# A change to a kernel

A Trainium2 kernel in raw Bass. Each change is traced through the code before it is run; then its result is given, and at the end why.

## The inputs

From the reference program:

~~~python
D_MODEL = 1024
BATCH = 1
SEQ = 512
DEPTH = 1
DEC_BATCH = 1
DEC_SEQ = 32
PAST_LEN = 1024
CHUNK = 64
EPS = 1e-6
H_A = 8
Q_LORA = 384
KV_LORA = 256
NOPE = 64
ROPE = 32
V_A = 64
ROPE_THETA = 10000.0
Q_BLOCK = 128
MLA_SCALE = (NOPE + ROPE) ** -0.5
H_B = 8
DH_B = 64
BAND_PREV = 8
BAND = (BAND_PREV + 1) * CHUNK
WINDOW_B = BAND_PREV * CHUNK
REL_CLIP = 256
BAND_SCALE = DH_B ** -0.5
PEER_HEADS = 8
N_KEYS = 128
N_EXPERTS = N_KEYS * N_KEYS
D_KEY = 256
TOPK = 16
PEER_BLOCK = 128
PLE_DIM = 256
IN_SPLITS = (Q_LORA, KV_LORA, ROPE, H_B * DH_B, H_B * DH_B, H_B * DH_B, D_MODEL, D_MODEL)
IN_COLS = sum(IN_SPLITS)
kernel_name = "hybrid_mla_band_peer_stream_step"
_drawn_inputs = setup_inputs
def setup_inputs(seed: int = 0) -> dict:
    key = jax.random.key(seed)
    ks = iter(jax.random.split(key, 40))
    nrm = lambda shape, s=1.0: jax.random.normal(next(ks), shape, jnp.float32) * s
    gain = lambda shape: 1.0 + nrm(shape, 0.05)
    wb = min(WINDOW_B, PAST_LEN)
    return {
        "x_prompt": nrm((BATCH, SEQ, D_MODEL)),
        "x_sample": nrm((DEC_BATCH, DEC_SEQ, D_MODEL)),
        "cache_latent": nrm((DEPTH, DEC_BATCH, PAST_LEN, KV_LORA)),
        "cache_krope": nrm((DEPTH, DEC_BATCH, PAST_LEN, ROPE)),
        "cache_band_k": nrm((DEPTH, DEC_BATCH, wb, H_B, DH_B)),
        "cache_band_v": nrm((DEPTH, DEC_BATCH, wb, H_B, DH_B)),
        "p_prompt": nrm((DEPTH, BATCH, SEQ, PLE_DIM)),
        "p_sample": nrm((DEPTH, DEC_BATCH, DEC_SEQ, PLE_DIM)),
        "g_mix": gain((DEPTH, D_MODEL)),
        "w_in": nrm((DEPTH, D_MODEL, IN_COLS), D_MODEL ** -0.5),
        "g_q_lora": gain((DEPTH, Q_LORA)),
        "g_kv_lora": gain((DEPTH, KV_LORA)),
        "w_uq": nrm((DEPTH, Q_LORA, H_A * (NOPE + ROPE)), Q_LORA ** -0.5),
        "w_uk": nrm((DEPTH, KV_LORA, H_A, NOPE), KV_LORA ** -0.5),
        "w_uv": nrm((DEPTH, KV_LORA, H_A, V_A), KV_LORA ** -0.5),
        "rel_bias": nrm((DEPTH, H_B, 2 * REL_CLIP + 1), 0.1),
        "w_a_proj": nrm((DEPTH, H_A * V_A, D_MODEL), (H_A * V_A) ** -0.5),
        "w_b_proj": nrm((DEPTH, H_B * DH_B, D_MODEL), (H_B * DH_B) ** -0.5),
        "w_out": nrm((DEPTH, D_MODEL, D_MODEL), D_MODEL ** -0.5),
        "g_ffn": gain((DEPTH, D_MODEL)),
        "w_query": nrm((DEPTH, D_MODEL, PEER_HEADS * D_KEY), D_MODEL ** -0.5),
        "sub_keys": nrm((DEPTH, PEER_HEADS, 2, N_KEYS, D_KEY // 2), (D_KEY // 2) ** -0.5),
        "expert_u": nrm((DEPTH, N_EXPERTS, D_MODEL), D_MODEL ** -0.5),
        "expert_v": nrm((DEPTH, N_EXPERTS, D_MODEL), 0.5),
        "g_ple": gain((DEPTH, D_MODEL)),
        "w_ple_gate": nrm((DEPTH, D_MODEL, D_MODEL), D_MODEL ** -0.5),
        "w_ple_proj": nrm((DEPTH, PLE_DIM, D_MODEL), PLE_DIM ** -0.5),
        "g_final": gain((D_MODEL,)),
    }
def setup_inputs(seed=0):
    import zlib
    import numpy as np
    out = dict(_drawn_inputs(seed))
    spreads = {}
    factors = {'g_q_lora': 4.268, 'rel_bias': 3.13, 'g_ple': 6.317}
    for name, (base, spread) in spreads.items():
        noise = np.random.default_rng([zlib.crc32(name.encode()), seed]).standard_normal(out[name].shape)
        drawn = base * np.exp(spread * noise) if base else spread * noise
        out[name] = __import__('jax').numpy.asarray(drawn.astype(out[name].dtype))
    for name, factor in factors.items():
        out[name] = (out[name] * factor).astype(out[name].dtype)
    return out
~~~

## The kernel

This version passes the check below. Parts that the changes do not touch are left out, as marked.

~~~python
from contextlib import ExitStack
import numpy as np
# ... lines 3 to 8 stand in the diff
AXX = mybir.AxisListType.X
AXXY = mybir.AxisListType.XY
P = 128
D = 1024
KD = D // P
SEQ, SAMP, PAST = 512, 32, 1024
T = SEQ + SAMP
H2 = T // 2
# ... lines 17 to 24 left out
MLA3 = MLAK // 3
NEG = -1e30
REMOVED = -3e38
EPS = 1e-6
QT = SEQ // P
TT = QT + 1
# ... lines 31 to 38 stand in the diff
G_MIX, G_FFN, G_PLE, G_FIN, G_Q, G_KV, G_END = 0, 8, 16, 24, 32, 35, 37
def tensor_wait(nc, k, pe, sem, value):
    pe.wait_ge(sem, value)
    nc.tensor.matmul(k.ps[:, 7, 511:512], k.const[:, C_ONES:C_ONES + P], k.const[:, C_ONES:C_ONES + 1],
                     start=True, stop=True)
def rows_of(tile):
    return P if tile < QT else SAMP
class Core:
    pass
def named_semaphores(nc, ctx, prefix, names):
    return [ctx.enter_context(nc.semaphore(f"{prefix}_{n}")) for n in names.split()]
def rms_norm(nc, k, name, sems, use, base, src, dst, chunks, gain, store=None, stores=0):
    squared, summed, rooted, inverted, normed, stored = sems
    with nc.Block(name) as block:
        @block.scalar
        def _(act):
            for c in range(chunks):
                if c >= 2:
                    act.wait_ge(summed, base + c - 1)
                nc.scalar.activation(k.square[:, c % 2, :], src(c), ACT.Square).then_inc(squared, 1)
            act.wait_ge(summed, base + chunks)
            nc.scalar.activation(k.rstd[:, :].rearrange("p (h t) -> p h t", h=2), k.ps[:, 0:2, 0:H2], ACT.Sqrt,
                                 bias=k.const[:, C_EPS:C_EPS + 1], scale=1.0 / (chunks * P)).then_inc(rooted, 1)
        @block.tensor
        def _(pe):
            for c in range(chunks):
                pe.wait_ge(squared, base + c + 1)
                for h in range(2):
                    last = nc.tensor.matmul(k.ps[:, h, 0:H2], k.const[:, C_ONES:C_ONES + P],
                                            k.square[:, c % 2, h * H2:(h + 1) * H2],
                                            start=c == 0, stop=c == chunks - 1)
                last.then_inc(summed, 1)
        @block.vector
        def _(dve):
            dve.wait_ge(rooted, use + 1)
            nc.vector.reciprocal(k.rstd[:, :], k.rstd[:, :]).then_inc(inverted, 1)
            dve.wait_ge(inverted, use + 1)
            for c in range(chunks):
                nc.vector.scalar_tensor_tensor(out=dst(c), in0=src(c), scalar=k.gain[:, gain + c:gain + c + 1],
                                               in1=k.rstd[:, :], op0=ALU.mult, op1=ALU.mult).then_inc(normed, 1)
        if store is not None:
            @block.sync
            def _(sp):
                sp.wait_ge(normed, base + chunks)
                for out, tile in store:
                    sp.dma_start(out, tile).then_inc(stored, 16)
                sp.wait_ge(stored, 16 * (stores + len(store)))
def accumulate(nc, out, pairs):
    n = len(pairs)
    for j, (lhs, rhs) in enumerate(pairs):
        last = nc.tensor.matmul(out, lhs, rhs, start=j == 0, stop=j == n - 1)
    return last
def load_inputs(nc, k, d):
    with nc.Block("load") as block, nc.semaphore("load_done") as loaded:
        @block.sync
        def _(sp):
            sp.dma_start(k.xT[:, :, :], d["xT"]).then_inc(loaded, 16)
            sp.dma_start(k.const[:, :], d["consts"]).then_inc(loaded, 16)
            sp.dma_start(k.gain[:, :], d["gains"]).then_inc(loaded, 16)
            sp.wait_ge(loaded, 48)
def latent_projection(nc, k, d, a):
    blocks = NQ + NC + 1
    with ExitStack() as ctx:
        w = ctx.enter_context(nc.sbuf_tensor("w_small", [P, 2, KD, P], F32))
        w0_in, w1_in, product, bank_free = named_semaphores(nc, ctx, "lp", "w0_in w1_in product bank_free")
        w_in = [w0_in, w1_in]
        with nc.Block("latent_projection") as block:
            @block.sync
            def _(sp):
                for s in range(2):
                    sp.dma_start(w[:, s], d["w_small"][s]).then_inc(w_in[s], 16)
                with sp.Fori(0, blocks // 2 - 1) as i:
                    for s in range(2):
                        sp.wait_ge(product, i * 4 + 2 * s + 2)
                        sp.dma_start(w[:, s], d["w_small"][bass.ds(i * 2 + (s + 2), 1)].rearrange("o p k m -> p (o k) m")
                                     ).then_inc(w_in[s], 16)
            @block.tensor
            def _(pe):
                pe.sem_inc(bank_free, 4)
                with pe.Fori(0, blocks // 2) as i:
                    for s in range(2):
                        pe.wait_ge(w_in[s], i * 16 + 16)
                        for h in range(2):
                            u = 2 * s + h
                            pe.wait_ge(bank_free, i * 4 + u + 1)
                            accumulate(nc, k.ps[:, u, 0:H2],
                                       [(w[:, s, c, :], k.hT[:, c, h * H2:(h + 1) * H2]) for c in range(KD)]
                                       ).then_inc(product, 1)
            @block.scalar
            def _(act):
                with act.Fori(0, blocks // 2) as i:
                    for s in range(2):
                        for h in range(2):
                            u = 2 * s + h
                            act.wait_ge(product, i * 4 + u + 1)
                            nc.scalar.activation(a.proj[:, bass.ds(i * 2 + s, 1), h * H2:(h + 1) * H2],
                                                 k.ps[:, u:u + 1, 0:H2], ACT.Copy).then_inc(bank_free, 1)
def rotary_key(nc, k, d, a):
    with ExitStack() as ctx:
        loaded, turned, summed, copied, flipped, kept, stored = named_semaphores(
            nc, ctx, "rk", "loaded turned summed copied flipped kept stored")
        with nc.Block("rotary_key") as block:
            @block.sync
            def _(sp):
# ... lines 143 to 147 left out
                sp.wait_ge(copied, 2)
                sp.dma_start(d["o_krope"], a.kdup[0:ROPE, :]).then_inc(stored, 16)
                sp.wait_ge(stored, 16)
            @block.vector
            def _(dve):
                dve.wait_ge(loaded, 64)
                nc.vector.tensor_tensor(a.turn[0:NOPE, :], a.proj[0:NOPE, NQ + NC, :], a.rope[0:NOPE, :],
                                        ALU.mult).then_inc(turned, 1)
                for c in range(NC):
                    nc.vector.tensor_copy(a.keyS[:, c, PAST:MLAK], a.proj[:, NQ + c, SEQ:T])
                dve.wait_ge(copied, 2)
                nc.vector.tensor_copy(a.kdupS[NOPE:P, PAST:MLAK], a.kdup[NOPE:P, SEQ:T]).then_inc(kept, 1)
# ... lines 160 to 173 left out
            def _(act):
                for h in range(2):
                    act.wait_ge(summed, h + 1)
                    nc.scalar.activation(a.kdup[:, h * H2:(h + 1) * H2], k.ps[:, h, 0:H2],
                                         ACT.Copy).then_inc(copied, 1)
                for t in range(TT):
# ... lines 180 to 182 left out
                    nc.scalar.activation(out, k.ps[0:r, 2 + t, 0:KVL], ACT.Copy).then_inc(kept, 1)
class Softmax:
    def __init__(self, nc, k, sems, band, sample_keys):
        self.nc, self.k, self.band, self.sample_keys = nc, k, band, sample_keys
        (self.scored, self.biased, self.peaked, self.exped, self.scaled, self.turned, self.probT, self.mixed,
         self.kept, self.inv_done) = sems
    def rows(self, u):
# ... lines 190 to 288 left out
def softmax_buffers(nc, k, ctx, keys, band):
# ... lines 290 to 292 left out
    k.peak, k.rawpeak, k.total, k.inverse = (
        ctx.enter_context(nc.sbuf_tensor(f"{p}_{n}", [P, 2], F32)) for n in ("peak", "rawpeak", "total", "inverse"))
# ... lines 295 to 298 left out
def band_attention(nc, k, d, a):
    with ExitStack() as ctx:
# ... lines 301 to 307 left out
        wq_in, wk_in, wv_in, cache_in, bias_in, projected, in_sbuf, stored, moved = named_semaphores(
# ... lines 309 to 417 left out
            def _(dve):
                with dve.Fori(0, PAIRS) as p:
                    dve.wait_ge(bias_in, p * 32 + 32)
                    sm.vector(dve, p)
def latent_attention(nc, k, d, a):
    with ExitStack() as ctx:
# ... lines 424 to 436 left out
        def load(sp, p):
            sp.dma_start(wq[:, :, :, :].rearrange("p a k m -> p (a k m)"),
                         d["w_uq"][bass.ds(p, 1)].rearrange("o p m -> p (o m)")).then_inc(w_in, 16)
            sp.dma_start(wk[:, :, :].rearrange("p a m -> p (a m)"),
                         d["w_ukT"][bass.ds(p, 1)].rearrange("o p m -> p (o m)")).then_inc(w_in, 16)
            sp.dma_start(wv[:, :, :, :].rearrange("p a k m -> p (a k m)"),
                         d["w_uv"][bass.ds(p, 1)].rearrange("o p m -> p (o m)")).then_inc(w_in, 16)
        with nc.Block("latent_attention") as block:
            @block.sync
            def _(sp):
                load(sp, 0)
                with sp.Fori(0, PAIRS - 1) as p:
                    sp.wait_ge(lowered, p + 1)
                    load(sp, p + 1)
            @block.tensor
            def _(pe):
                with pe.Fori(0, PAIRS) as p:
# ... lines 454 to 460 left out
                    for hh in range(2):
# ... lines 462 to 465 left out
                        for c in range(NC):
                            for h in range(2):
                                bank = (4 + 4 * hh + 2 * c + h) % 8
# ... lines 469 to 495 left out
                    def values(u):
                        r = sm.rows(u)
                        for c in range(NC):
                            pairs = []
# ... lines 500 to 512 left out
            def _(act):
                with act.Fori(0, PAIRS) as p:
# ... lines 515 to 525 left out
                    def keep(u):
                        r, bank = sm.rows(u), 5 + u % 2
# ... lines 528 to 557 left out
def gated_merge(nc, k, d, a):
    KC = 2 * KD + 2 * PAIRS
    with ExitStack() as ctx:
        w = ctx.enter_context(nc.sbuf_tensor("gm_w", [P, 2, KC, P], F32))
        gate = ctx.enter_context(nc.sbuf_tensor("gm_gate", [P, 2, T], F32))
        w0_in, w1_in, gated, valued, gate_done, term, merged = named_semaphores(
            nc, ctx, "gm", "w0_in w1_in gated valued gate_done term merged")
        w_in = [w0_in, w1_in]
        def load(sp, s, m):
            sp.dma_start(w[:, s], d["w_merge"][bass.ds(m, 1)].rearrange("o p k m -> p (o k) m")).then_inc(w_in[s], 16)
        with nc.Block("gated_merge") as block:
            @block.sync
            def _(sp):
                for s in range(2):
                    load(sp, s, s)
                with sp.Fori(0, KD // 2 - 1) as i:
                    for s in range(2):
                        sp.wait_ge(valued, i * 4 + 2 * s + 2)
                        load(sp, s, i * 2 + (s + 2))
# ... lines 577 to 596 left out
            def _(act):
                with act.Fori(0, KD // 2) as i:
                    for s in range(2):
                        act.wait_ge(merged, i * 2 + s)
                        for b in range(2):
                            act.wait_ge(gated, i * 4 + 2 * s + b + 1)
                            nc.scalar.activation(gate[:, b, :].rearrange("p (h t) -> p h t", h=2),
                                                 k.ps[:, 2 * b:2 * b + 2, 0:H2], ACT.Sigmoid).then_inc(gate_done, 1)
# ... lines 605 to 616 left out
def output_projection(nc, k, d, a):
    with ExitStack() as ctx:
        w = ctx.enter_context(nc.sbuf_tensor("op_w", [P, 2, KD, P], F32))
        w0_in, w1_in, product, bank_free = named_semaphores(nc, ctx, "op", "w0_in w1_in product bank_free")
        w_in = [w0_in, w1_in]
        def load(sp, s, m):
            sp.dma_start(w[:, s], d["w_out"][bass.ds(m, 1)].rearrange("o p k m -> p (o k) m")).then_inc(w_in[s], 16)
        with nc.Block("output_projection") as block:
            @block.sync
            def _(sp):
                for s in range(2):
                    load(sp, s, s)
                with sp.Fori(0, KD // 2 - 1) as i:
                    for s in range(2):
                        sp.wait_ge(product, i * 4 + 2 * s + 2)
                        load(sp, s, i * 2 + (s + 2))
# ... lines 633 to 645 left out
            def _(dve):
                with dve.Fori(0, KD // 2) as i:
                    for s in range(2):
                        for h in range(2):
                            u = 2 * s + h
                            dve.wait_ge(product, i * 4 + u + 1)
                            x = k.xT[:, bass.ds(i * 2 + s, 1), h * H2:(h + 1) * H2]
                            nc.vector.tensor_tensor(x, x, k.ps[:, u:u + 1, 0:H2], ALU.add).then_inc(bank_free, 1)
def retrieve(nc, k, d, f):
    with ExitStack() as ctx:
# ... lines 656 to 658 left out
        rest = ctx.enter_context(nc.sbuf_tensor("r_rest", [P, TT, NK], F32))
# ... lines 660 to 678 left out
        def load(sp, s, m):
            sp.dma_start(w[:, s], d["w_query"][bass.ds(m, 1)].rearrange("o p k m -> p (o k) m")).then_inc(w_in[s], 16)
        with nc.Block("retrieve") as block:
            @block.sync
            def _(sp):
                for s in range(2):
                    load(sp, s, s)
                with sp.Fori(0, HEADS - 1) as i:
                    for s in range(2):
                        sp.wait_ge(scored, i * 2 + s + 1)
                        load(sp, s, i * 2 + (s + 2))
            @block.tensor
            def _(pe):
# ... lines 692 to 708 left out
                pe.wait_ge(step, HEADS * STEPS)
                for j in range(3 * TT):
# ... lines 711 to 714 left out
                    nc.tensor.transpose(k.ps[:, j % 4, 0:r], res[0:r, a, t, :],
                                        k.const[0:r, C_IDENT:C_IDENT + r]).then_inc(turned, 1)
            @block.scalar
            def _(act):
                with act.Fori(0, HEADS) as i:
                    for s in range(2):
                        act.wait_ge(queried, i * 2 + s + 1)
                        act.wait_ge(scored, i * 2)
                        nc.scalar.activation(qT[:, s, :].rearrange("p (h t) -> p h t", h=2),
                                             k.ps[:, 2 * s:2 * s + 2, 0:H2], ACT.Copy).then_inc(q_in_sbuf, 1)
                    for s in range(2):
# ... lines 726 to 729 left out
                        nc.scalar.activation(score[0:SAMP, s, QT, :], k.ps[0:SAMP, 5 + 2 * s, 0:P],
                                             ACT.Copy).then_inc(score_in, 1)
                    act.wait_ge(exp_ready, i + 1)
                    nc.scalar.activation(best[:, :, :], best[:, :, :], ACT.Exp).then_inc(exped, 1)
                for j in range(3 * TT):
                    a, t = j // TT, j % TT
                    act.wait_ge(turned, j + 1)
                    nc.scalar.activation(f.pick[:, a, t * P:t * P + rows_of(t)], k.ps[:, j % 4, 0:rows_of(t)],
                                         ACT.Copy).then_inc(turn_free, 1)
            @block.vector
            def _(dve):
                nc.vector.memset(score[:, :, QT, :], 0.0).then_inc(reset, 1)
                dve.wait_ge(reset, 1)
                dve.sem_inc(score_free, 2)
                with dve.Fori(0, HEADS) as i:
                    n, waits = [0], [0]
                    def done(ins):
                        n[0] += 1
                        ins.then_inc(step, 1)
                    def after():
                        vector_wait(step, i * STEPS + n[0])
                    def vector_wait(sem, value):
                        dve.wait_ge(sem, value)
# ... lines 753 to 801 left out
                    nc.vector.tensor_tensor(best[:, :, :], best[:, :, :],
                                            tot[:, :].unsqueeze(2).to_broadcast([P, TT, TOPK]),
                                            ALU.subtract).then_inc(exp_ready, 1)
                    dve.wait_ge(exped, i + 1)
                    done(nc.vector.tensor_reduce(tot[:, :], best[:, :, :], AXX, ALU.add))
                    after()
                    done(nc.vector.reciprocal(tot[:, :], tot[:, :]))
                    after()
                    done(nc.vector.tensor_tensor(res[:, 2, :, bass.ds(i * TOPK, TOPK)], best[:, :, :],
                                                 tot[:, :].unsqueeze(2).to_broadcast([P, TT, TOPK]), ALU.mult))
# ... lines 812 to 948 stand in the diff
        w = ctx.enter_context(nc.sbuf_tensor("le_w", [P, 2, KD + KP, P], F32))
        pT = ctx.enter_context(nc.sbuf_tensor("le_p", [P, KP, T], F32))
        gate = ctx.enter_context(nc.sbuf_tensor("le_gate", [P, 2, T], F32))
        p_in, w0_in, w1_in, gated, valued, gate_done, term, added = named_semaphores(
            nc, ctx, "le", "p_in w0_in w1_in gated valued gate_done term added")
        w_in = [w0_in, w1_in]
        def load(sp, s, m):
            sp.dma_start(w[:, s], d["w_ple"][bass.ds(m, 1)].rearrange("o p k m -> p (o k) m")).then_inc(w_in[s], 16)
        with nc.Block("layer_embedding") as block:
# ... lines 958 to 967 left out
            def _(pe):
                pe.wait_ge(p_in, 16)
                with pe.Fori(0, KD // 2) as i:
                    for s in range(2):
# ... lines 972 to 976 left out
                        last.then_inc(gated, 1)
# ... lines 978 to 983 left out
            def _(act):
                with act.Fori(0, KD // 2) as i:
                    for s in range(2):
                        act.wait_ge(added, i * 2)
                        act.wait_ge(gated, i * 2 + s + 1)
                        nc.scalar.activation(gate[:, s, :].rearrange("p (h t) -> p h t", h=2),
                                             k.ps[:, 4 * s:4 * s + 2, 0:H2], ACT.Sigmoid).then_inc(gate_done, 1)
            @block.vector
            def _(dve):
                with dve.Fori(0, KD // 2) as i:
                    for s in range(2):
# ... lines 995 to 997 left out
                        nc.vector.tensor_tensor(g, g, k.ps[:, 4 * s + 2:4 * s + 4, 0:H2], ALU.mult).then_inc(term, 1)
                        dve.wait_ge(term, i * 2 + s + 1)
                        x = k.xT[:, bass.ds(i * 2 + s, 1), :]
                        nc.vector.tensor_tensor(x, x, gate[:, s:s + 1, :], ALU.add).then_inc(added, 1)
def stream_step(nc, d):
    with ExitStack() as ctx:
        k = Core()
        def sb(name, shape, dtype=F32, c=ctx):
            return c.enter_context(nc.sbuf_tensor(name, shape, dtype))
        k.ps = ctx.enter_context(nc.psum_tensor("banks", [P, 8, 512], F32))
        k.xT = sb("xT", [P, KD, T])
        k.hT = sb("hT", [P, KD, T])
        k.const = sb("const", [P, C_END])
        k.gain = sb("gain", [P, G_END])
        k.rstd = sb("rstd", [P, T])
        norm_sems = named_semaphores(nc, ctx, "norm", "squared summed rooted inverted normed stored")
        norms = [0, 0, 0]
        def norm(name, src, dst, chunks, gain, store=None):
            with nc.sbuf_tensor(f"{name}_square", [P, 2, T], F32) as k.square:
                rms_norm(nc, k, name, norm_sems, norms[0], norms[1], src, dst, chunks, gain, store, norms[2])
# ... lines 1018 to 1022 left out
        with ExitStack() as mixer:
# ... lines 1024 to 1027 left out
            with ExitStack() as mla:
# ... lines 1029 to 1039 left out
                with nc.sbuf_tensor("turn", [P, T], F32) as a.turn:
                    rotary_key(nc, k, d, a)
                latent_attention(nc, k, d, a)
            band_attention(nc, k, d, a)
            gated_merge(nc, k, d, a)
            output_projection(nc, k, d, a)
        norm("norm_ffn", lambda c: k.xT[:, c, :], lambda c: k.hT[:, c, :], KD, G_FFN)
        with ExitStack() as ffn:
# ... lines 1048 to 1066 stand in the diff
             [(d["o_y"], k.hT[:, :, :])])
def kernel(**inputs):
    import concourse.bacc as bacc
    from concourse.bass_utils import run_bass_kernel_spmd
    x = {n: np.asarray(v) for n, v in inputs.items()}
    def blocks(w):
        kk, m = w.shape
        return np.ascontiguousarray(w.reshape(kk // P, P, m // P, P).transpose(2, 1, 0, 3))
    def feature_major(v):
        return np.ascontiguousarray(v.T.reshape(v.shape[1] // P, P, v.shape[0]).transpose(1, 0, 2))
# ... lines 1077 to 1083 left out
    arrays = {}
# ... lines 1085 to 1088 left out
        arrays[n] = blocks(w_in[:, o[j]:o[j + 1]])
# ... lines 1090 to 1103 left out
    arrays["cache_krT"] = np.concatenate([x["cache_krope"][0, 0].T] * 2)
    bk = x["cache_band_k"][0, 0].reshape(WIN, PAIRS, P)
    bv = x["cache_band_v"][0, 0].reshape(WIN, PAIRS, P)
    arrays["cache_bkT"] = bk.transpose(1, 2, 0)
    arrays["cache_bv"] = bv.reshape(QT, P, PAIRS, P).transpose(2, 1, 0, 3)
    arrays["cache_bv_kept"] = bv[SAMP:].reshape(WIN - SAMP, PAIRS * P)
    rel = x["rel_bias"][0]
    clip = (rel.shape[1] - 1) // 2
    dist = np.arange(P)[:, None] - (np.arange(WIN + P) - WIN)[None]
    bias = rel[:, np.clip(dist, -clip, clip) + clip]
    bias[:, :64, WIN + 64:] = NEG
# ... lines 1115 to 1121 stand in the diff
    half = ROPE // 2
    freqs = (np.float32(10000.0) ** (-np.arange(half, dtype=np.float32) / np.float32(half))).astype(np.float32)
    pos = np.concatenate([np.arange(SEQ), PAST + np.arange(SAMP)]).astype(np.float32)
    ang = (freqs[:, None] * pos[None]).astype(np.float32)
    cos, sin = np.cos(ang), np.sin(ang)
    arrays["rope"] = np.concatenate([cos, cos, -sin, sin] * 2).astype(np.float32)
    const = np.zeros((P, C_END), np.float32)
    const[:, C_IDENT:C_IDENT + P] = np.eye(P)
    const[:, C_ONES:C_ONES + P] = 1.0
    const[:, C_IOTA:C_IOTA + P] = np.arange(P)
    const[:, C_DUP:C_DUP + P] = np.arange(P)[:, None] % ROPE == np.arange(P)[None] % ROPE
    const[0, C_MASKL:C_MASKL + 64] = 1.0
    const[0, C_MASKR + 64:C_MASKR + P] = NEG
    const[:, C_EPS] = EPS
    arrays["consts"] = const
    outs = {"o_y": [P, KD, T], "o_latent": [P, NC, T], "o_krope": [ROPE, T], "o_bkT": [PAIRS, P, SEQ],
            "o_bkS": [PAIRS, P, WIN], "o_bv": [PAIRS, P, QT, P], "o_bvS": [PAIRS, SAMP, P],
            "o_bvold": [WIN - SAMP, PAIRS * P]}
    nc = bacc.Bacc("TRN2", target_bir_lowering=False, num_devices=1)
    arrays = {n: np.ascontiguousarray(v) for n, v in arrays.items()}
    d = {n: nc.dram_tensor(f"in_{n}", v.shape, mybir.dt.from_np(v.dtype), kind="ExternalInput").ap()
# ... lines 1143 to 1148 stand in the diff
        return v.transpose(2, 1, 0).reshape(v.shape[2], -1)
    y, latent = token_major(r["o_y"]), token_major(r["o_latent"])
    krope = r["o_krope"].T
    band_k = r["o_bkT"].transpose(2, 0, 1).reshape(1, 1, SEQ, HEADS, 64)
    band_kS = r["o_bkS"].transpose(2, 0, 1).reshape(1, 1, WIN, HEADS, 64)
    band_v = r["o_bv"].transpose(2, 1, 0, 3).reshape(1, 1, SEQ, HEADS, 64)
    band_vS = np.concatenate([r["o_bvold"], r["o_bvS"].transpose(1, 0, 2).reshape(SAMP, PAIRS * P)])
    return (y[None, :SEQ], y[None, SEQ:], latent[None, None, :SEQ], krope[None, None, :SEQ], band_k, band_v,
            latent[None, None, SEQ:], krope[None, None, SEQ:], band_kS, band_vS.reshape(1, 1, WIN, HEADS, 64))
~~~

## The check

Each version is built for the chip and then run in the instruction-level simulator with its race detector on. The run must end, and the outputs must be finite and agree with the reference within bounds. A version can fail by a data race, a semaphore race, a deadlock, NaN or inf, wrong values, a read of memory that it has not written, or a refusal by the build. The simulator fills memory that was never written with NaN and refuses most reads of bytes that still belong to an earlier tile.

## Change 1, to the kernel above

~~~diff
--- before.py
+++ after.py
@@ -3,6 +3,7 @@
 import concourse.bass as bass
 from concourse import mybir
 F32 = mybir.dt.float32
+F32R = mybir.dt.float32r
 U32 = mybir.dt.uint32
 ALU = mybir.AluOpType
 ACT = mybir.ActivationFunctionType
@@ -31,8 +32,6 @@
 NK = 128
 TOPK = 16
 UNITS = 2 * QT + 1
-GPASS = 2
-IP = NK // GPASS
 GB = 2
 GT = 8
 C_IDENT, C_ONES, C_IOTA, C_DUP, C_MASKL, C_MASKR, C_EPS, C_END = 0, 128, 256, 384, 512, 640, 768, 769
@@ -812,137 +811,237 @@
                     after()
                     assert n[0] == STEPS, n[0]
 STEPS = 3 * 4 * TT + TT + 3 + 2 * (2 * TT + 1) + 4
-def gate_matrix(nc, k, f, sems, g):
-    hot, product, bank_free = sems
-    groups = T // GT
-    first = C_IOTA + g * IP
-    base = g * groups
-    with nc.Block(f"gate_matrix{g}") as block:
+def split_activations(nc, k, f):
+    with nc.Block("split_activations") as block, nc.semaphore("sa_high") as high, nc.semaphore("sa_low") as low:
+        @block.scalar
+        def _(act):
+            for c in range(KD):
+                nc.scalar.activation(f.hH[:, c, :], k.hT[:, c, :], ACT.Copy).then_inc(high, 1)
         @block.vector
         def _(dve):
-            with dve.Fori(0, groups // 2) as i:
-                for s in range(2):
-                    dve.wait_ge(product, i * 2 + (base + s))
-                    for j in range(GT):
-                        t = bass.ds(i * (2 * GT) + (s * GT + j), 1)
-                        nc.vector.tensor_scalar(f.hotJ[:, s, j, :], k.const[:, C_IOTA:C_IOTA + NK], f.pick[:, 1, t],
-                                                None, ALU.is_equal)
-                        last = nc.vector.tensor_scalar(f.hotI[:, s, j, :], k.const[:, first:first + IP],
-                                                       f.pick[:, 0, t], f.pick[:, 2, t], ALU.is_equal, ALU.mult)
-                    last.then_inc(hot, 1)
-        @block.tensor
-        def _(pe):
-            if g == 0:
-                pe.sem_inc(bank_free, 4)
-            with pe.Fori(0, groups // 4) as i:
-                for s in range(4):
-                    pe.wait_ge(hot, i * 4 + (base + s + 1))
-                    pe.wait_ge(bank_free, i * 4 + (base + s + 1))
-                    for j in range(GT):
-                        last = nc.tensor.matmul(k.ps[:, s, j * IP:(j + 1) * IP], f.hotJ[:, s % 2, j, :],
-                                                f.hotI[:, s % 2, j, :], start=True, stop=True)
-                    last.then_inc(product, 1)
-        @block.scalar
-        def _(act):
-            with act.Fori(0, groups // 4) as i:
-                for s in range(4):
-                    act.wait_ge(product, i * 4 + (base + s + 1))
-                    nc.scalar.activation(f.gates[:, :, bass.ds(i * (4 * GT) + s * GT, GT)],
-                                         k.ps[:, s, :].rearrange("p (t i) -> p i t", t=GT),
-                                         ACT.Copy).then_inc(bank_free, 1)
-def expert_pass(nc, k, d, f, sems, g):
-    u_in, v_in, hidden, activated, weighted, mixed, added = sems
-    n = IP // GB
-    HU = 2 * GB
-    YU = 2 * KD
-    hb, yb, lb = g * n * HU, g * n * YU, g * n * 16
-    def halves(h):
-        return slice(h * H2, (h + 1) * H2)
-    with nc.Block(f"expert_pass{g}") as block:
-        @block.sync
-        def _(sp):
-            def load(s, b):
-                sp.dma_start(f.u[:, s], d["u"][bass.ds(b * GB + (g * IP + s), 1)].rearrange("o p k m -> p (o k) m")
-                             ).then_inc(u_in[s], 16)
-            for s in range(GB):
-                load(s, 0)
-            with sp.Fori(0, n - 1) as b:
+            for c in range(KD):
+                dve.wait_ge(high, c + 1)
+                nc.vector.tensor_tensor(f.hL[:, c, :], k.hT[:, c, :], f.hH[:, c, :].bitcast(F32),
+                                        ALU.subtract).then_inc(low, 1)
+def gate_matrix(nc, k, f, d):
+    GROUPS = P // GT
+    HB = GT // 2
+    with ExitStack() as ctx:
+        hotJ = ctx.enter_context(nc.sbuf_tensor("hotJ", [P, 2, GT, NK], F32))
+        hotI = ctx.enter_context(nc.sbuf_tensor("hotI", [P, 2, GT, NK], F32))
+        stage = [ctx.enter_context(nc.sbuf_tensor(f"stage{j}", [P, NK, P], F32)) for j in range(2)]
+        second, first, gated, used, copied, *stored = named_semaphores(
+            nc, ctx, "gx", "second first gated used copied stored0 stored1")
+        def chunks():
+            return [(t, t * GROUPS, rows_of(t) // GT) for t in range(TT)]
+        with nc.Block("gate_matrix") as block:
+            @block.vector
+            def _(dve):
+                iota = k.const[:, C_IOTA:C_IOTA + NK].unsqueeze(1).to_broadcast([P, GT, NK])
+                with dve.Fori(0, T // GT // 2) as i:
+                    for s in range(2):
+                        tokens = bass.ds(i * (2 * GT) + s * GT, GT)
+                        dve.wait_ge(used, i * 2 + s + 1)
+                        nc.vector.tensor_tensor(hotI[:, s], f.pick[:, 0, tokens].unsqueeze(2).to_broadcast([P, GT, NK]),
+                                                iota, ALU.is_equal).then_inc(first, 1)
+                        nc.vector.tensor_tensor(hotJ[:, s], f.pick[:, 1, tokens].unsqueeze(2).to_broadcast([P, GT, NK]),
+                                                iota, ALU.is_equal).then_inc(second, 1)
+            @block.gpsimd
+            def _(pool):
+                with pool.Fori(0, T // GT // 2) as i:
+                    for s in range(2):
+                        tokens = bass.ds(i * (2 * GT) + s * GT, GT)
+                        pool.wait_ge(first, i * 2 + s + 1)
+                        nc.gpsimd.tensor_tensor(hotI[:, s], hotI[:, s],
+                                                f.pick[:, 2, tokens].unsqueeze(2).to_broadcast([P, GT, NK]),
+                                                ALU.mult).then_inc(gated, 1)
+            @block.tensor
+            def _(pe):
+                pe.sem_inc(used, 2)
+                with pe.Fori(0, T // GT // 2) as i:
+                    for s in range(2):
+                        pe.wait_ge(second, i * 2 + s + 1)
+                        pe.wait_ge(gated, i * 2 + s + 1)
+                        for j in range(GT):
+                            if j % HB == 0:
+                                bank = 2 * s + j // HB
+                                pe.wait_ge(copied, i * 4 + bank + 1)
+                            last = nc.tensor.matmul(k.ps[:, bank, (j % HB) * NK:(j % HB + 1) * NK], hotJ[:, s, j, :],
+                                                    hotI[:, s, j, :], start=True, stop=True)
+                        last.then_inc(used, 1)
+            @block.scalar
+            def _(act):
+                act.sem_inc(copied, 4)
+                for t, g0, groups in chunks():
+                    if t >= 2:
+                        act.wait_ge(stored[t % 2], 16 * (t // 2))
+                    with act.Fori(0, groups // 2) as i:
+                        for s in range(2):
+                            act.wait_ge(used, i * 2 + (g0 + s + 3))
+                            for q in range(2):
+                                nc.scalar.activation(stage[t % 2][:, :, bass.ds(i * (2 * GT) + (s * GT + q * HB), HB)],
+                                                     k.ps[:, 2 * s + q, :].rearrange("p (t i) -> p i t", t=HB),
+                                                     ACT.Copy).then_inc(copied, 1)
+            @block.sync
+            def _(sp):
+                for t, g0, groups in chunks():
+                    sp.wait_ge(copied, 4 + 2 * (g0 + groups))
+                    sp.dma_start(d["gates"][:, :, t * P:t * P + rows_of(t)].rearrange("i j t -> j i t"),
+                                 stage[t % 2][:, :, 0:rows_of(t)]).then_inc(stored[t % 2], 16)
+                for j in range(2):
+                    sp.wait_ge(stored[j], 16 * len(range(j, TT, 2)))
+def expert_pass(nc, k, d, f):
+    n = NK // GB
+    HU, YU = 2 * GB, 2 * KD
+    with ExitStack() as ctx:
+        u = ctx.enter_context(nc.sbuf_tensor("ex_u", [P, GB, D], F32))
+        v = ctx.enter_context(nc.sbuf_tensor("ex_v", [P, GB, D], F32))
+        gate = ctx.enter_context(nc.sbuf_tensor("ex_gate", [P, GB, T], F32))
+        hid = ctx.enter_context(nc.sbuf_tensor("ex_hidden", [P, GB, T], F32))
+        uH, uL, vH, vL = (ctx.enter_context(nc.sbuf_tensor(f"ex_{x}", [P, GB, D], F32R)) for x in ("uH", "uL", "vH", "vL"))
+        wH, wL = (ctx.enter_context(nc.sbuf_tensor(f"ex_{x}", [P, 2, GB, T], F32R)) for x in ("wH", "wL"))
+        (u0, u1, v0, v1, g0, g1, u_high, u_low, v_high, v_low, hidden, activated, gated, rounded, weighted,
+         hidden_free, mixed, added) = named_semaphores(
+            nc, ctx, "ex", "u0 u1 v0 v1 g0 g1 u_high u_low v_high v_low hidden activated gated rounded weighted "
+            "hidden_free mixed added")
+        u_in, v_in, g_in = (u0, u1), (v0, v1), (g0, g1)
+        def halves(h):
+            return slice(h * H2, (h + 1) * H2)
+        with nc.Block("expert_pass") as block:
+            @block.sync
+            def _(sp):
+                def load(x, name, sem, b, s):
+                    sp.dma_start(x[:, s, :], d[name][bass.ds(b * GB + s, 1)].rearrange("o p m -> p (o m)")
+                                 ).then_inc(sem[s], 16)
+                for x, name, sem in ((u, "u", u_in), (v, "v", v_in)):
+                    for s in range(GB):
+                        load(x, name, sem, 0, s)
                 for s in range(GB):
-                    sp.wait_ge(hidden, b * HU + (hb + 2 * s + 2))
-                    load(s, b + 1)
-        @block.gpsimd
-        def _(pool):
-            def load(s, b):
-                pool.dma_start(f.v[:, s], d["v"][bass.ds(b * GB + (g * IP + s), 1)].rearrange("o p m -> p (o m)")
-                               ).then_inc(v_in[s], 16)
-            for s in range(GB):
-                load(s, 0)
-            with pool.Fori(0, n - 1) as b:
-                pool.wait_ge(mixed, b * YU + (yb + YU))
+                    load(gate, "gates", g_in, 0, s)
+                with sp.Fori(0, n - 1) as b:
+                    for s in range(GB):
+                        sp.wait_ge(u_low, b * GB + s + 1)
+                        load(u, "u", u_in, b + 1, s)
+                    for s in range(GB):
+                        sp.wait_ge(gated, b * GB + s + 1)
+                        load(gate, "gates", g_in, b + 1, s)
+                    for s in range(GB):
+                        sp.wait_ge(v_low, b * GB + s + 1)
+                        load(v, "v", v_in, b + 1, s)
+            @block.scalar
+            def _(act):
+                def split_u(b, s):
+                    act.wait_ge(u_in[s], b * 16 + 16)
+                    nc.scalar.activation(uH[:, s, :], u[:, s, :], ACT.Copy).then_inc(u_high, 1)
+                def split_v(b, s):
+                    act.wait_ge(v_in[s], b * 16 + 16)
+                    nc.scalar.activation(vH[:, s, :], v[:, s, :], ACT.Copy).then_inc(v_high, 1)
+                def step(b, first=False, final=False):
+                    for s in range(GB):
+                        act.wait_ge(hidden_free, b * GB + s + 1)
+                        for h in range(2):
+                            act.wait_ge(hidden, b * HU + 2 * s + h + 1)
+                            nc.scalar.activation(hid[:, s, halves(h)], k.ps[:, 2 * s + h, 0:H2],
+                                                 ACT.Gelu).then_inc(activated, 1)
+                        if not final:
+                            split_u(b + 1, s)
+                    if not first:
+                        act.wait_ge(mixed, b * YU)
+                        for s in range(GB):
+                            split_v(b, s)
                 for s in range(GB):
-                    load(s, b + 1)
-        @block.tensor
-        def _(pe):
-            def hide(b, first):
+                    split_u(0, s)
                 for s in range(GB):
-                    pe.wait_ge(u_in[s], b * 16 + (lb + 16))
-                    for h in range(2):
-                        if not first:
-                            pe.wait_ge(activated, b * HU + (hb + 2 * s + h + 1 - HU))
-                        accumulate(nc, k.ps[:, 2 * s + h, 0:H2],
-                                   [(f.u[:, s, c, :], k.hT[:, c, halves(h)]) for c in range(KD)]).then_inc(hidden, 1)
-            def mix(b):
-                pe.wait_ge(weighted, b * HU + (hb + 2 * HU))
-                for s in range(GB):
-                    pe.wait_ge(v_in[s], b * 16 + (lb + 16))
-                for c in range(KD):
-                    for h in range(2):
-                        y = 2 * c + h
-                        pe.wait_ge(added, b * YU + (yb + y + 1))
-                        for s in range(GB):
-                            last = nc.tensor.matmul(k.ps[:, 4 + y % 4:5 + y % 4, 0:H2], f.v[:, s, c * P:(c + 1) * P],
-                                                    f.gates[:, bass.ds(b * GB + s, 1), halves(h)],
-                                                    start=s == 0, stop=s == GB - 1)
-                        last.then_inc(mixed, 1)
-            if g == 0:
+                    split_v(0, s)
+                act.sem_inc(hidden_free, GB)
+                step(0, first=True)
+                with act.Fori(1, n - 1) as b:
+                    step(b)
+                step(n - 1, final=True)
+            @block.gpsimd
+            def _(pool):
+                def low(x, xH, xL, high, sem, b, s):
+                    pool.wait_ge(high, b * GB + s + 1)
+                    nc.gpsimd.tensor_tensor(xL[:, s, :], x[:, s, :], xH[:, s, :].bitcast(F32),
+                                            ALU.subtract).then_inc(sem, 1)
+                def low_u(b):
+                    for s in range(GB):
+                        low(u, uH, uL, u_high, u_low, b, s)
+                def low_v(b):
+                    for s in range(GB):
+                        low(v, vH, vL, v_high, v_low, b, s)
+                low_u(0)
+                low_v(0)
+                low_u(1)
+                with pool.Fori(1, n - 1) as b:
+                    low_u(b + 1)
+                    low_v(b)
+                low_v(n - 1)
+            @block.tensor
+            def _(pe):
+                def hide(b, first=False):
+                    for s in range(GB):
+                        pe.wait_ge(u_low, b * GB + s + 1)
+                        for h in range(2):
+                            if not first:
+                                pe.wait_ge(activated, b * HU + (2 * s + h + 1 - HU))
+                            pairs = []
+                            for c in range(KD):
+                                rows = slice(c * P, (c + 1) * P)
+                                pairs += [(uH[:, s, rows], f.hH[:, c, halves(h)]), (uH[:, s, rows], f.hL[:, c, halves(h)]),
+                                          (uL[:, s, rows], f.hH[:, c, halves(h)])]
+                            accumulate(nc, k.ps[:, 2 * s + h, 0:H2], pairs).then_inc(hidden, 1)
+                def mix(b, parity):
+                    pe.wait_ge(weighted, b * GB + GB)
+                    pe.wait_ge(v_low, b * GB + GB)
+                    for c in range(KD):
+                        rows = slice(c * P, (c + 1) * P)
+                        for h in range(2):
+                            y = 2 * c + h
+                            pe.wait_ge(added, b * YU + y + 1)
+                            pairs = []
+                            for s in range(GB):
+                                high, low = wH[:, parity, s, halves(h)], wL[:, parity, s, halves(h)]
+                                pairs += [(vH[:, s, rows], high), (vH[:, s, rows], low), (vL[:, s, rows], high)]
+                            accumulate(nc, k.ps[:, 4 + y % 4, 0:H2], pairs).then_inc(mixed, 1)
                 pe.sem_inc(added, 4)
-            hide(0, True)
-            with pe.Fori(0, n - 1) as b:
-                hide(b + 1, False)
-                mix(b)
-            mix(n - 1)
-        @block.scalar
-        def _(act):
-            if g == 0:
-                act.sem_inc(weighted, HU)
-            with act.Fori(0, n) as b:
-                for s in range(GB):
-                    for h in range(2):
-                        j = 2 * s + h
-                        act.wait_ge(hidden, b * HU + (hb + j + 1))
-                        act.wait_ge(weighted, b * HU + (hb + j + 1))
-                        nc.scalar.activation(f.act[:, s:s + 1, halves(h)], k.ps[:, j:j + 1, 0:H2],
-                                             ACT.Gelu).then_inc(activated, 1)
-        @block.vector
-        def _(dve):
-            def weight(b):
-                for s in range(GB):
-                    for h in range(2):
-                        dve.wait_ge(activated, b * HU + (hb + 2 * s + h + 1))
-                        w = f.gates[:, bass.ds(b * GB + s, 1), halves(h)]
-                        nc.vector.tensor_tensor(w, w, f.act[:, s:s + 1, halves(h)], ALU.mult).then_inc(weighted, 1)
-            def add(b):
-                for c in range(KD):
-                    for h in range(2):
-                        y = 2 * c + h
-                        dve.wait_ge(mixed, b * YU + (yb + y + 1))
-                        x = k.xT[:, c:c + 1, halves(h)]
-                        nc.vector.tensor_tensor(x, x, k.ps[:, 4 + y % 4:5 + y % 4, 0:H2], ALU.add).then_inc(added, 1)
-            weight(0)
-            with dve.Fori(0, n - 1) as b:
-                weight(b + 1)
-                add(b)
-            add(n - 1)
+                hide(0, first=True)
+                with pe.Fori(0, n - 2, 2) as b:
+                    for j in range(2):
+                        hide(b + (j + 1))
+                        mix(b + j, j)
+                hide(n - 1)
+                mix(n - 2, 0)
+                mix(n - 1, 1)
+            @block.vector
+            def _(dve):
+                def weigh(b, parity):
+                    for s in range(GB):
+                        dve.wait_ge(activated, b * HU + 2 * s + 2)
+                        dve.wait_ge(g_in[s], b * 16 + 16)
+                        nc.vector.tensor_tensor(hid[:, s, :], hid[:, s, :], gate[:, s, :], ALU.mult).then_inc(gated, 1)
+                        dve.wait_ge(gated, b * GB + s + 1)
+                        nc.vector.tensor_copy(wH[:, parity, s, :], hid[:, s, :]).then_inc(rounded, 1)
+                        dve.wait_ge(rounded, b * GB + s + 1)
+                        nc.vector.tensor_tensor(wL[:, parity, s, :], hid[:, s, :], wH[:, parity, s, :].bitcast(F32),
+                                                ALU.subtract).then_inc(weighted, 1)
+                        dve.wait_ge(weighted, b * GB + s + 1)
+                        dve.sem_inc(hidden_free, 1)
+                def add(b):
+                    for c in range(KD):
+                        for h in range(2):
+                            y = 2 * c + h
+                            dve.wait_ge(mixed, b * YU + y + 1)
+                            x = k.xT[:, c, halves(h)]
+                            nc.vector.tensor_tensor(x, x, k.ps[:, 4 + y % 4, 0:H2], ALU.add).then_inc(added, 1)
+                weigh(0, 0)
+                with dve.Fori(0, n - 2, 2) as b:
+                    for j in range(2):
+                        weigh(b + (j + 1), 1 - j)
+                        add(b + j)
+                weigh(n - 1, 1)
+                add(n - 2)
+                add(n - 1)
 def layer_embedding(nc, k, d):
     KP = 256 // P
     with ExitStack() as ctx:
@@ -1048,19 +1147,10 @@
             f = Core()
             f.pick = sb("pick", [P, 3, T], c=ffn)
             retrieve(nc, k, d, f)
-            f.gates = sb("gates", [P, IP, T], c=ffn)
-            gate_sems = named_semaphores(nc, ffn, "gate", "hot product bank_free")
-            u0, u1, v0, v1, *rest = named_semaphores(nc, ffn, "ex", "u0 u1 v0 v1 hidden activated weighted mixed added")
-            for g in range(GPASS):
-                with ExitStack() as c:
-                    f.hotJ = sb(f"hotJ{g}", [P, 2, GT, NK], c=c)
-                    f.hotI = sb(f"hotI{g}", [P, 2, GT, IP], c=c)
-                    gate_matrix(nc, k, f, gate_sems, g)
-                with ExitStack() as c:
-                    f.u = sb(f"u{g}", [P, GB, KD, P], c=c)
-                    f.v = sb(f"v{g}", [P, GB, D], c=c)
-                    f.act = sb(f"act{g}", [P, GB, T], c=c)
-                    expert_pass(nc, k, d, f, [[u0, u1], [v0, v1], *rest], g)
+            gate_matrix(nc, k, f, d)
+            f.hH, f.hL = (ffn.enter_context(nc.sbuf_tensor(n, [P, KD, T], F32R)) for n in ("hH", "hL"))
+            split_activations(nc, k, f)
+            expert_pass(nc, k, d, f)
         norm("norm_ple", lambda c: k.xT[:, c, :], lambda c: k.hT[:, c, :], KD, G_PLE)
         layer_embedding(nc, k, d)
         norm("norm_final", lambda c: k.xT[:, c, :], lambda c: k.hT[:, c, :], KD, G_FIN,
@@ -1115,7 +1205,7 @@
     arrays["bias"] = bias.reshape(PAIRS, 2, P, WIN + P).transpose(0, 2, 1, 3)
     dist = (WIN + np.arange(SAMP))[:, None] - np.arange(BANDK)[None]
     arrays["biasS"] = rel[:, np.clip(dist, -clip, clip) + clip].reshape(PAIRS, 2 * SAMP, BANDK)
-    arrays["u"] = x["expert_u"][0].reshape(NK, NK, KD, P).transpose(0, 3, 2, 1)
+    arrays["u"] = x["expert_u"][0].reshape(NK, NK, KD, P).transpose(0, 3, 2, 1).reshape(NK, P, D)
     arrays["v"] = x["expert_v"][0].reshape(NK, NK, D)
     arrays["gains"] = np.concatenate([columns(x[n].reshape(-1)) for n in
                                       ("g_mix", "g_ffn", "g_ple", "g_final", "g_q_lora", "g_kv_lora")], 1)
@@ -1143,6 +1233,7 @@
          for n, v in arrays.items()}
     for n, shape in outs.items():
         d[n] = nc.dram_tensor(n, shape, F32, kind="ExternalOutput").ap()
+    d["gates"] = nc.dram_tensor("gates_scratch", [NK, NK, T], F32, kind="Internal").ap()
     stream_step(nc, d)
     r = run_bass_kernel_spmd(nc, [{f"in_{n}": v for n, v in arrays.items()}], core_ids=[0]).results[0]
     def token_major(v):
~~~

### Trace

1. The hunks, in order.
- `F32R` is added; `GPASS` and `IP` go.
- `split_activations` is new: `hH`, `hL` [P,8,544], semaphores `sa_high`, `sa_low`.
- `gate_matrix` is rewritten: `hotJ`, `hotI` [P,2,8,128], two `stage` tiles [P,128,128], banks 0-3, semaphores first/second/gated/used/copied/stored0/stored1, output to DRAM `gates`.
- `expert_pass` is rewritten: one pass of n=64, fp32 tiles `u v gate hid`, F32R tiles `uH uL vH vL wH wL`, banks 0-3 hidden and 4-7 mixed, 18 semaphores.
- `stream_step` calls these once each; the host reshapes `u` to [128,128,1024]; `d["gates"]` is Internal DRAM [128,128,544].

2. Space. The printed residents are xT 17408, hT 17408, const 3076, gain 148, rstd 2176 and pick 6528, together 46744 bytes per partition. `gate_matrix` adds 16384+131072, giving 194200. `expert_pass` adds hH/hL 34816, u/v 16384, gate/hid 8704, four splits 32768 and wH/wL 17408, giving 156824. The Trainium skill gives about 208 KiB (212992) usable, so both fit with more than 18000 bytes over.

3. Hot tiles in `gate_matrix`. T//GT=68 groups, 34 trips of two. DVE waits `used >= i*2 + s + 1`, and PE first adds 2. Groups 0 and 1 run at once; group 2 needs 3, so group 0 must be finished; group 67 needs 68, so 66 groups are finished, the last of them group 65 in the same slot. Could Pool's in-place multiply on `hotI` meet a DVE rewrite? PE waits `gated`, then increments `used`, so Pool is covered. PE also waits `second`. Pool touches only SBUF, and each core works elementwise on its own partitions.

4. Banks. `bank = 2 * s + j // HB` takes 4 tokens × 128 = 512 fp32, one bank. PE waits `copied >= i*4 + bank + 1` with 4 preset: copy m-4 must be over. ACT copies in order 2s+q, the same numbering, and each chunk has an even number of groups (16,16,16,16,4), so the parity holds across chunks. ACT waits `used >= i*2 + (g0+s+3)`: group 0 needs 3, one completion; group 67 (g0=64, i=1, s=1) needs 70 = 2+68. Repeated `start=True` in one bank clears bits, not data, and nothing accumulates across the four columns. These lines close the bank question.

5. Stage and DRAM. SP waits `4 + 2*(g0+groups)`: 36 for chunk 0, 140 for chunk 4, equal to 4+136 copies. ACT waits stored0≥16 at t=2, stored1≥16 at t=3, stored0≥32 at t=4. No two DMAs on one semaphore overlap, because the next store follows copies that waited on the earlier one. The final waits are 48 and 32. The chunks cover 4·128+32=544 tokens, so every byte of `gates` is written before the block ends. The largest store has 16384 runs, about 1024 per DMA engine, well below 65535.

6. Indices. The matmul has `hotJ` as stationary, so PSUM rows are j and columns i; `p (t i) -> p i t` gives stage[j,i,t]; the store turns it to gates[i,j,t]. The load of row b*2+s gives [j,t], matching hidden [j,t] from `uH[:, s, rows]`, since host `u` is [i,p,c·128+j]. `v` is [i,j,D]. Consistent.

7. `split_activations`. DVE waits `high >= c+1` before reading `hH`. `low` is never waited on inside the block. Could the PE read `hL` early? `expert_pass` is in a later Block, and the printed lines also leave other blocks' closing increments to the block boundary, such as `added` of `layer_embedding`. The semaphores sit inside the Block's `with`, as `load_done` does; their release is builder behaviour that is not printed, and remains a small residual doubt.

8. `u` path. SP reloads u after `u_low >= b*2+s+1`; that Pool op waited on `u_high`, so both readers are over. ACT overwrites `uH[s]` for b+1 only after `hidden >= b*4+2s+2` in the same `step`, when hide(b) slot s is complete. `uL` for b+1 follows `u_high`, hence follows that wait too. PE waits only `u_low`, which implies `u_high`. First: u_low 1,2; last: 127,128.

9. `v` path. split_v(b) waits `mixed >= b*16`, all of mix(b-1). `vL` follows `v_high`. PE's `v_low >= b*2+2` covers both slots. Pool's order u0 v0 u1, then u2 v1, … u63 v62, v63 matches ACT's order.

10. `hid` and `w`. ACT waits `hidden_free >= b*2+s+1` with 2 preset by itself: index 2 needs one release, that of slot 0. Can DVE's `sem_inc` arrive before ACT's preset? Its first increment follows `activated`, which follows ACT's preset, so the mixed increments are ordered. DVE increments after `wait_ge(weighted, ...)`, when the `hid` read is over. weigh(b+1) into a parity comes after add(b-1), which waited for all of mix(b-1); parities 0,1,0,…,1 agree with mix. The gate load waits `gated`.

11. Adds. DVE's final `add(n-2)`, `add(n-1)` touch the same x without a direct wait. Add (63,y) waits mixed 1008+y+1; that PE group waited `added >= 1008+y+1`, meaning adds through index 1004+y are complete, later than 992+y. The read-after-write is closed through the PE. Earlier adds are separated by the self-waits in weigh. Bank 4+y%4 reuse follows the same `added` count; banks 0-3 follow `activated`.

12. Deadlock. Is there a loop through ACT's early split_u(b+1,0), standing before Gelu (b,1)? It needs u(b+1), issued by SP after u_low(b) and after v(b)'s load, which needs v_low(b-1), from split_v(b-1) in the prior step; that needed mix(b-2). The adds behind mix(b-2) follow weigh(b-1), whose Gelus are also in the prior step, before its split_v. hide(b+1) needs split_u(b+1), before ACT's wait on mix(b-1). No cycle; the tail hide(63), mix(62), mix(63) has ACT's final step and Pool's low_v(63).

13. Operands. Both matmul operands are F32R, written as F32R by ACT, DVE or Pool; the residual reads use `bitcast(F32)`. Widths are 128 and 272, within one bank. All two-input DVE operands start at partition 0. The three products drop only the low×low term, so values should stay near fp32. Legality of F32R as a Pool output is something the Trainium skill does not say.

14. Forecast. No fault was found. The riskiest new access is ACT rewriting `uH` while hide may still read it, closed by `act.wait_ge(hidden, b * HU + 2 * s + h + 1)` before `split_u(b + 1, s)`. What doubt remains is with the builder and F32R. The version should pass.

Verdict before the run: it passes the check (chance of passing: 82 in 100).

### Result

The version passed the check.

## Why change 1 passed

A near version failed with a semaphore race:

~~~text
SemaphoreRace: SP (I-2887) increments semaphore 180:gates_stored from 16 to 32 and is not ordered after Activation (I-2752)'s wait for it >= 16, which can be met by SP (I-2885) (incremented it to 16) and also by this update: on hardware the wait may pass after either.
~~~

From that version to this one:

~~~diff
--- before.py
+++ after.py
@@ -824,5 +824,5 @@
                 nc.vector.tensor_tensor(f.hL[:, c, :], k.hT[:, c, :], f.hH[:, c, :].bitcast(F32),
                                         ALU.subtract).then_inc(low, 1)
-def gate_matrix(nc, k, f, d, stored):
+def gate_matrix(nc, k, f, d):
     GROUPS = P // GT
     HB = GT // 2
@@ -831,5 +831,6 @@
         hotI = ctx.enter_context(nc.sbuf_tensor("hotI", [P, 2, GT, NK], F32))
         stage = [ctx.enter_context(nc.sbuf_tensor(f"stage{j}", [P, NK, P], F32)) for j in range(2)]
-        second, first, gated, used, copied = named_semaphores(nc, ctx, "gx", "second first gated used copied")
+        second, first, gated, used, copied, *stored = named_semaphores(
+            nc, ctx, "gx", "second first gated used copied stored0 stored1")
         def chunks():
             return [(t, t * GROUPS, rows_of(t) // GT) for t in range(TT)]
@@ -874,5 +875,5 @@
                 for t, g0, groups in chunks():
                     if t >= 2:
-                        act.wait_ge(stored, 16 * (t - 1))
+                        act.wait_ge(stored[t % 2], 16 * (t // 2))
                     with act.Fori(0, groups // 2) as i:
                         for s in range(2):
@@ -887,6 +888,7 @@
                     sp.wait_ge(copied, 4 + 2 * (g0 + groups))
                     sp.dma_start(d["gates"][:, :, t * P:t * P + rows_of(t)].rearrange("i j t -> j i t"),
-                                 stage[t % 2][:, :, 0:rows_of(t)]).then_inc(stored, 16)
-                sp.wait_ge(stored, 16 * TT)
+                                 stage[t % 2][:, :, 0:rows_of(t)]).then_inc(stored[t % 2], 16)
+                for j in range(2):
+                    sp.wait_ge(stored[j], 16 * len(range(j, TT, 2)))
 def expert_pass(nc, k, d, f):
     n = NK // GB
@@ -1146,9 +1148,8 @@
             f.pick = sb("pick", [P, 3, T], c=ffn)
             retrieve(nc, k, d, f)
-            with nc.semaphore("gates_stored") as stored:
-                gate_matrix(nc, k, f, d, stored)
-                f.hH, f.hL = (ffn.enter_context(nc.sbuf_tensor(n, [P, KD, T], F32R)) for n in ("hH", "hL"))
-                split_activations(nc, k, f)
-                expert_pass(nc, k, d, f)
+            gate_matrix(nc, k, f, d)
+            f.hH, f.hL = (ffn.enter_context(nc.sbuf_tensor(n, [P, KD, T], F32R)) for n in ("hH", "hL"))
+            split_activations(nc, k, f)
+            expert_pass(nc, k, d, f)
         norm("norm_ple", lambda c: k.xT[:, c, :], lambda c: k.hT[:, c, :], KD, G_PLE)
         layer_embedding(nc, k, d)
~~~

The place most easily broken is the drain of the two `stage` tiles. SP waits `copied` 36, then 68, and issues the stores of chunks 0 and 1 without waiting for the first, so both can be in flight.

In the near version both added 16 to `gates_stored`, and ACT at t=2 waited `16 * (t - 1)` = 16 before refilling `stage[0]`. The message says SP (I-2885) and SP (I-2887) could each meet Activation (I-2752)'s wait; likely these are the stores of chunks 0 and 1. The second store reads `stage[1]`, and some of its increments can help fill the count of 16 while the first store still reads `stage[0]`.

Here `.then_inc(stored[t % 2], 16)` gives each tile its own semaphore, with `act.wait_ge(stored[t % 2], 16 * (t // 2))`. On `stored0`, chunk 2's store waits for `copied` 100, reached only by copies ACT issues after its t=2 wait; chunk 4's store likewise follows the wait for 32. On `stored1`, chunk 3's store follows the wait for 16. No later increment can meet an earlier wait.

The rule is in the message. The Trainium skill's DMA page adds that two DMAs sharing a semaphore mix their 16 engine completions, and asks for one per in-flight slot. On a chip the near version could refill `stage[0]` during its store (not run).

The trace in hindsight. The forecast was right. Step 5 decided it: it ran ACT's waits (`stored0` 16 and 32, `stored1` 16) and showed that the next store on a semaphore "follows copies that waited on the earlier one". That is the property the near version lacks.

Recounted: 194200 and 156824 bytes, `copied` 36 to 140, `used` 70, final waits 48 and 32, and added indices 1004+y against 992+y all hold.

Step 14 ranked the `uH` rewrite as riskiest; the near run points to the `stage` stores instead. Steps 7 and 13 left builder behaviour open: the unwaited `sa_low` across the block boundary, and F32R written by Pool. The pass settles both for build and simulator only.

To carry over. When double-buffered tiles are drained by DMAs that can overlap, and a refill waits for its own tile's store alone, check that each tile has its own completion semaphore, and that the next increment on it can only follow the wait for the previous one, or the increments which that wait counted.
